# Fold the gMLP layer-norm gain and bias into the spatial gate, with changed staging, column table and sample-row store

A Trainium2 kernel in raw Bass, reviewed for correctness before it was run.

## The reference

~~~python
import jax, jax.numpy as jnp
from jax import lax
import numpy as np
D_MODEL = 1024
BATCH = 1
SEQ = 512
DEPTH = 1
DEC_BATCH = 1
DEC_SEQ = 32
PAST_LEN = 256
CHUNK = 64
GMLP_CHUNK = 128
GMLP_GROUPS = 8
WIDTH_A = D_MODEL
GMLP_HEAD = WIDTH_A // GMLP_GROUPS
WIDTH_B = D_MODEL
CONV_WIDTH = 3
D_FF = ((8 * D_MODEL // 3 + 255) // 256) * 256
EPS = 1e-6
SPLITS = (WIDTH_A, WIDTH_A, WIDTH_B, WIDTH_B, WIDTH_B, D_MODEL, D_MODEL)
IN_COLS = sum(SPLITS)
SPLIT_IDX = tuple(int(i) for i in np.cumsum(SPLITS)[:-1])
kernel_name = "hybrid_gmlp_shortconv_streaming_step"
def rmsnorm(x, g):
    xf = x.astype(jnp.float32)
    r = lax.rsqrt(jnp.mean(xf * xf, axis=-1, keepdims=True) + EPS)
    return (xf * r).astype(x.dtype) * g
def layernorm(x, g, b):
    xf = x.astype(jnp.float32)
    mu = jnp.mean(xf, axis=-1, keepdims=True)
    var = jnp.mean(jnp.square(xf - mu), axis=-1, keepdims=True)
    return ((xf - mu) * lax.rsqrt(var + EPS)).astype(x.dtype) * g + b
def spatial_gate(v, w_s, b_s):
    bsz, L, _ = v.shape
    n_chunks = -(-L // GMLP_CHUNK)
    pad = n_chunks * GMLP_CHUNK - L
    vp = jnp.pad(v, ((0, 0), (0, pad), (0, 0)))
    vr = vp.reshape(bsz, n_chunks, GMLP_CHUNK, GMLP_GROUPS, GMLP_HEAD)
    mask = jnp.tril(jnp.ones((GMLP_CHUNK, GMLP_CHUNK), dtype=bool))
    ws = jnp.where(mask[None], w_s, jnp.zeros_like(w_s))
    out = jnp.einsum('gij,bcjgd->bcigd', ws, vr) + b_s.T[None, None, :, :, None]
    return out.reshape(bsz, n_chunks * GMLP_CHUNK, WIDTH_A)[:, :L]
def mixer(xn, conv_prev, w_in, ln_g, ln_b, w_s, b_s, conv_w, w_pa, w_pb, w_o):
    z = xn @ w_in
    u_a, v_a, bg, cg, hh, ga, gb = jnp.split(z, SPLIT_IDX, axis=-1)
    u = jax.nn.gelu(u_a, approximate=False)
    v = layernorm(jax.nn.gelu(v_a, approximate=False), ln_g, ln_b)
    a = u * spatial_gate(v, w_s, b_s)
    L = xn.shape[1]
    xc = jnp.concatenate([conv_prev, cg * hh], axis=1)
    conv = conv_w[0] * xc[:, :L] + conv_w[1] * xc[:, 1:L + 1] + conv_w[2] * xc[:, 2:]
    bconv = bg * conv
    m = jax.nn.sigmoid(ga) * (a @ w_pa) + jax.nn.sigmoid(gb) * (bconv @ w_pb)
    return m @ w_o, xc[:, -(CONV_WIDTH - 1):], v
def swiglu(x, w_gate, w_up, w_down):
    return (jax.nn.silu(x @ w_gate) * (x @ w_up)) @ w_down
def trunk(x, conv_states, norm_mix, w_in, ln_g, ln_b, w_s, b_s, conv_w,
          w_pa, w_pb, w_o, norm_ffn, w_gate, w_up, w_down, norm_final):
    new_conv, new_v = [], []
    for l in range(DEPTH):
        mo, c_new, v_rows = mixer(rmsnorm(x, norm_mix[l]), conv_states[l], w_in[l], ln_g[l], ln_b[l],
                                  w_s[l], b_s[l], conv_w[l], w_pa[l], w_pb[l], w_o[l])
        x = x + mo
        x = x + swiglu(rmsnorm(x, norm_ffn[l]), w_gate[l], w_up[l], w_down[l])
        new_conv.append(c_new)
        new_v.append(v_rows)
    return rmsnorm(x, norm_final), jnp.stack(new_conv), jnp.stack(new_v)
def setup_inputs(seed: int = 0) -> dict:
    key = jax.random.key(seed)
    ks = jax.random.split(key, 20)
    f32 = jnp.float32
    def nrm(k, shape, scale):
        return jax.random.normal(k, shape, f32) * scale
    return {
        "x_prompt": nrm(ks[0], (BATCH, SEQ, D_MODEL), 1.0),
        "x_sample": nrm(ks[1], (DEC_BATCH, DEC_SEQ, D_MODEL), 1.0),
        "state_conv": nrm(ks[2], (DEPTH, DEC_BATCH, CONV_WIDTH - 1, WIDTH_B), 1.0),
        "norm_mix": 1.0 + nrm(ks[3], (DEPTH, D_MODEL), 0.02),
        "w_in": nrm(ks[4], (DEPTH, D_MODEL, IN_COLS), D_MODEL ** -0.5),
        "gmlp_ln_g": 1.0 + nrm(ks[5], (DEPTH, WIDTH_A), 0.02),
        "gmlp_ln_b": nrm(ks[6], (DEPTH, WIDTH_A), 0.02),
        "w_s": nrm(ks[7], (DEPTH, GMLP_GROUPS, GMLP_CHUNK, GMLP_CHUNK), GMLP_CHUNK ** -0.5),
        "b_s": 1.0 + nrm(ks[8], (DEPTH, GMLP_GROUPS, GMLP_CHUNK), 0.02),
        "conv_w": nrm(ks[9], (DEPTH, CONV_WIDTH, WIDTH_B), CONV_WIDTH ** -0.5),
        "w_pa": nrm(ks[10], (DEPTH, WIDTH_A, D_MODEL), WIDTH_A ** -0.5),
        "w_pb": nrm(ks[11], (DEPTH, WIDTH_B, D_MODEL), WIDTH_B ** -0.5),
        "w_o": nrm(ks[12], (DEPTH, D_MODEL, D_MODEL), 0.5 * D_MODEL ** -0.5),
        "norm_ffn": 1.0 + nrm(ks[13], (DEPTH, D_MODEL), 0.02),
        "w_gate": nrm(ks[14], (DEPTH, D_MODEL, D_FF), D_MODEL ** -0.5),
        "w_up": nrm(ks[15], (DEPTH, D_MODEL, D_FF), D_MODEL ** -0.5),
        "w_down": nrm(ks[16], (DEPTH, D_FF, D_MODEL), 0.5 * D_FF ** -0.5),
        "norm_final": 1.0 + nrm(ks[17], (D_MODEL,), 0.02),
    }
def reference(x_prompt, x_sample, state_conv, norm_mix, w_in, gmlp_ln_g, gmlp_ln_b, w_s, b_s,
              conv_w, w_pa, w_pb, w_o, norm_ffn, w_gate, w_up, w_down, norm_final):
    params = (norm_mix, w_in, gmlp_ln_g, gmlp_ln_b, w_s, b_s, conv_w,
              w_pa, w_pb, w_o, norm_ffn, w_gate, w_up, w_down, norm_final)
    zero_conv = jnp.zeros((DEPTH, x_prompt.shape[0], CONV_WIDTH - 1, WIDTH_B), dtype=x_prompt.dtype)
    y_prompt, new_conv_prompt, _ = trunk(x_prompt, zero_conv, *params)
    y_sample, new_conv_sample, new_gmlp_v_sample = trunk(x_sample, state_conv, *params)
    return (y_prompt, y_sample, new_conv_prompt, new_conv_sample, new_gmlp_v_sample)
_drawn_inputs = setup_inputs
def setup_inputs(seed=0):
    import zlib
    import numpy as np
    out = dict(_drawn_inputs(seed))
    spreads = {}
    factors = {'gmlp_ln_g': 20.011,
     'gmlp_ln_b': 20.207,
     'b_s': 21.651,
     'norm_ffn': 6.997,
     'norm_final': 23.437,
     'state_conv': 3.262}
    for name, (base, spread) in spreads.items():
        noise = np.random.default_rng([zlib.crc32(name.encode()), seed]).standard_normal(out[name].shape)
        drawn = base * np.exp(spread * noise) if base else spread * noise
        out[name] = __import__('jax').numpy.asarray(drawn.astype(out[name].dtype))
    for name, factor in factors.items():
        out[name] = (out[name] * factor).astype(out[name].dtype)
    return out
~~~

## The kernel before

This version passed the check below.

Parts that the change does not touch are left out, as marked.

~~~python
from contextlib import ExitStack
import concourse.bass as bass
from concourse import mybir
F32 = mybir.dt.float32
F32R = mybir.dt.float32r
ALU = mybir.AluOpType
ACT = mybir.ActivationFunctionType
P = 128
EPS = 1e-6
PHASES = {
    "v": (1, 4, 2),
    "mix": (4, 4, 2),
    "merge_a": (4, 2, 2),
    "merge_b": (4, 2, 2),
    "out": (2, 2, 2),
    "ffn_1": (6, 2, 2),
    "down_1": (4, 2, 1),
    "ffn_2": (5, 2, 2),
    "down_2": (4, 2, 1),
}
class Phase:
    def __init__(self, name, unit0, tile0, taken):
# ... lines 23 to 25 left out
        self.taken = taken
    def in_iter(self, pair, units):
        return sum(2 for s in range(units) if self.per_unit == 2 or s % 2 == pair)
    def unit(self, j, s):
        return self.unit0 + s + self.units * j
    def loads(self, j, s):
# ... lines 32 to 48 left out
def trunk_kernel(nc, x_prompt, x_sample, state_conv, norm_mix, w_in, ln_g, ln_b, w_s, b_s, conv_w,
                 w_pa, w_pb, w_o, norm_ffn, w_gate, w_up, w_down, norm_final,
                 y_prompt, y_sample, conv_prompt, conv_sample, v_sample):
    D = w_in.shape[1]
    NP, NS = x_prompt.shape[1], x_sample.shape[1]
    N = NP + NS
    HALF = N // 2
    KD = D // P
    NF = w_gate.shape[2] // P
    NF1 = 2 * PHASES["ffn_1"][0]
    NF2 = NF - NF1
    CH = NP // P
    ROWS = [P] * CH + [NS]
    UNIT = KD * 2 * P
    XC = N + 4
    CV = XC - 2
    POOL_V = 4
    ACT_Y = (1, 3)
    H1P = NP - HALF
    ph = make_phases()
    ctx = ExitStack()
    with ctx:
        start = (nc.sbuf_base + 63) // 64 * 64
        place = [start]
        def sb(name, shape, dt=F32, at=None):
            size = 4
# ... lines 75 to 84 left out
        act_hi, hi_at = sb("act_hi", [P, 3 * KD, N], F32R)
        act_lo, lo_at = sb("act_lo", [P, 3 * KD, N], F32R)
        XN, A0, B0, M0, H0 = 0, KD, 2 * KD, KD, KD
        resid, resid_at = sb("resid", [P, KD, N])
        tok, tok_at = sb("tok", [P, CH + 1, D])
        wsbs, wsbs_at = sb("wsbs", [P, 2, D])
        mixbuf, mixbuf_at = sb("mixbuf", [P, XC + 4 + (CH + 1) * P + P])
        ident, _ = sb("ident", [P, P])
        ones, _ = sb("ones", [P, P])
        rows48, _ = sb("rows48", [6 * KD, P])
        cols48, _ = sb("cols48", [P, 6 * KD])
        g1_cols, _ = sb("g1_cols", [P, KD])
        r_x, _ = sb("r_x", [P, N])
        r_x2, _ = sb("r_x2", [P, N])
        states, _ = sb("states", [P, 4, KD])
        states_out, _ = sb("states_out", [4 * KD, P])
        stats, _ = sb("stats", [P, CH + 1, 2, 6])
        meanvar, _ = sb("meanvar", [P, CH + 1, 2])
        sumsq, _ = sb("sumsq", [P, CH + 1])
        msq, _ = sb("msq", [P, CH + 1])
        root, _ = sb("root", [P, CH + 1])
        rstd, _ = sb("rstd", [P, CH + 1])
        newton, _ = sb("newton", [P, CH + 1])
        assert place[0] <= nc.sbuf_usable_end
        g1_rows, _ = sb("g1_rows", [KD, P], at=hi_at + A0 * N * 4)
        lng_all, _ = sb("lng_all", [P, D], at=hi_at + A0 * N * 4 + 4 * D)
        lnb_all, _ = sb("lnb_all", [P, D], at=hi_at + A0 * N * 4 + 8 * D)
        ws_in, _ = sb("ws_in", [P, KD, P], at=hi_at + A0 * N * 4 + 12 * D)
        r_diag_x, _ = sb("r_diag_x", [P, CH + 1, P], at=lo_at + A0 * N * 4)
        junk, _ = sb("junk", [P, D], at=lo_at + A0 * N * 4 + 8 * D)
        gelu_v, _ = sb("gelu_v", [P, 2, N], at=lo_at + A0 * N * 4 + 12 * D)
        gf_all, _ = sb("gf_all", [P, D], at=hi_at + (A0 + NF1) * N * 4)
        c_sb, _ = sb("c_sb", [P, 2, N], at=resid_at)
        u_sb, _ = sb("u_sb", [P, 2, N], at=resid_at + 8 * N)
        prod, _ = sb("prod", [P, N], at=resid_at + 16 * N)
        conv, _ = sb("conv", [P, 2, CV], at=resid_at + 20 * N)
        assert 20 * N + 8 * CV <= KD * N * 4
        m_a, _ = sb("m_a", [P, KD, N], at=tok_at)
        sq_sum, _ = sb("sq_sum", [P, N], at=tok_at)
        sq_one, _ = sb("sq_one", [P, N], at=tok_at + 4 * N)
        r_all, _ = sb("r_all", [P, N], at=tok_at + 8 * N)
# ... lines 126 to 138 left out
        ps_main = ctx.enter_context(nc.psum_tensor("ps_main", [P, 2, 2, 512], F32))
        ps_t = ctx.enter_context(nc.psum_tensor("ps_t", [P, 2, 512], F32))
        ps_g = ctx.enter_context(nc.psum_tensor("ps_g", [P, 2, 512], F32))
# ... lines 142 to 145 left out
        def sem(name):
            return ctx.enter_context(nc.semaphore(name))
# ... lines 148 to 182 left out
        gelu_done = sem("gelu_done")
        u_done = sem("u_done")
        sig_done = sem("sig_done")
        x_hi = sem("x_hi")
        x_ready = sem("x_ready")
        v_turned = sem("v_turned")
        v_in_tok = sem("v_in_tok")
        stats_done = sem("stats_done")
        v_centred = sem("v_centred")
        v_step = sem("v_step")
        v_ready = sem("v_ready")
        v_ready_dve = sem("v_ready_dve")
        staged_half = sem("staged_half")
        staged = sem("staged")
        gated = sem("gated")
        gate_out = sem("gate_out")
        b_ready = sem("b_ready")
        a_ready = sem("a_ready")
        states_copied = sem("states_copied")
        states_turned = sem("states_turned")
        states_ready = sem("states_ready")
# ... lines 204 to 232 left out
        def _(sp):
            def row_blocks(w, rows, n, width):
                return w[0, rows, bass.ds(width * n, width)].rearrange("(k p) n -> p k n", p=P)
            def slot_free(p, j, s):
                sp.wait_ge(raw_loaded[s % 2], 16)
                sp.wait_ge(lo_ready, p.unit(j, s) - 2)
            def load(p, j, s, w, n):
                slot_free(p, j, s)
                dst = w_raw[:, s % 2, :].rearrange("p (k n) -> p k n", k=KD)
                sp.dma_start(dst, row_blocks(w, slice(0, D), n, 2 * P)).then_inc(raw_loaded[s % 2], 16)
            def load_down(p, j, s, row, blocks):
                slot_free(p, j, s)
                dst = w_raw[:, s % 2, 0:blocks * P].rearrange("p (k n) -> p k n", k=blocks)
                src = row_blocks(w_down, slice(row, row + blocks * P), 2 * j + s, P)
                sp.dma_start(dst, src).then_inc(raw_loaded[s % 2], 16)
            def x_rows(c):
                return x_prompt[0, c * P:(c + 1) * P, :] if c < CH else x_sample[0]
            def load_x(c):
                sp.dma_start(tok[0:ROWS[c], c, :], x_rows(c)).then_inc(x_loaded[c], 16)
            V0, BG, CG, HH, GA, GB = (n * D // (2 * P) for n in range(1, 7))
            sp.dma_start(g1_rows[:], norm_mix[0].rearrange("(m c) -> m c", c=P)).then_inc(g1_loaded, 16)
# ... lines 254 to 256 left out
            for n, done in ((0, raw_loaded[0]), (1, first_loaded)):
                dst = w_raw[:, 0, n * UNIT // 2:(n + 1) * UNIT // 2].rearrange("p (k n) -> p k n", k=KD // 2)
                sp.dma_start(dst, row_blocks(w_in, slice(n * D // 2, (n + 1) * D // 2), V0, 2 * P)).then_inc(done, 16)
            load_x(3)
            load_x(4)
            pv = ph["v"]
            dst = w_raw[:, 1, :].rearrange("p (k n) -> p k n", k=KD)
            sp.dma_start(dst, row_blocks(w_in, slice(0, D), V0 + 1, 2 * P)).then_inc(raw_loaded[1], 16)
            r = 0
            for src, n in ((state_conv[0, 0].rearrange("w (m c) -> (w m) c", c=P), 2 * KD),
                           (conv_w[0].rearrange("w (m c) -> (w m) c", c=P), 3 * KD),
                           (norm_ffn[0].rearrange("(m c) -> m c", c=P), KD)):
                sp.dma_start(rows48[r:r + n, :], src).then_inc(rows_loaded, 16)
                r += n
            sp.dma_start(ws_in[:], w_s[0].rearrange("g i j -> i g j")).then_inc(ws_loaded, 16)
            sp.dma_start(bs_all[:].rearrange("p g i -> p (g i)"),
                         b_s.rearrange("a g i -> a (g i)").to_broadcast((P, D))).then_inc(bs_loaded, 16)
            sp.dma_start(lng_all[:], ln_g[0:1, :].to_broadcast((P, D))).then_inc(ln_loaded, 16)
            sp.dma_start(lnb_all[:], ln_b[0:1, :].to_broadcast((P, D))).then_inc(ln_loaded, 16)
            sp.wait_ge(first_lo, 2)
            sp.dma_start(w_raw[:, 0, :].rearrange("p (k n) -> p k n", k=KD),
                         row_blocks(w_in, slice(0, D), V0 + 2, 2 * P)).then_inc(raw_loaded[0], 16)
            load(pv, 0, 3, w_in, V0 + 3)
            with sp.Fori(0, 4) as j:
                for s, part in enumerate((CG, HH, BG, 0)):
                    load(ph["mix"], j, s, w_in, j + part)
            sp.wait_ge(v_ready_dve, CH + 1 - POOL_V)
            sp.dma_start(v_sample[0, 0], tok[0:NS, CH, :]).then_inc(v_stored, 16)
            with sp.Fori(0, 4) as j:
                load(ph["merge_a"], j, 0, w_in, j + GA)
                load(ph["merge_a"], j, 1, w_pa, j)
            sp.wait_ge(states_ready, 1)
            sp.dma_start(conv_prompt[0, 0].rearrange("w (m c) -> (w m) c", c=P),
                         states_out[0:2 * KD, :]).then_inc(stored, 16)
            sp.dma_start(conv_sample[0, 0].rearrange("w (m c) -> (w m) c", c=P),
                         states_out[2 * KD:4 * KD, :]).then_inc(stored, 16)
            with sp.Fori(0, 4) as j:
# ... lines 294 to 301 left out
            with sp.Fori(0, 4) as j:
                for s in range(2):
                    load_down(ph["down_1"], j, s, 0, NF1)
            sp.dma_start(gf_all[:], norm_final.rearrange("(a d) -> a d", a=1).to_broadcast((P, D))).then_inc(gf_loaded, 16)
            with sp.Fori(0, NF2 // 2) as j:
                load(ph["ffn_2"], j, 0, w_gate, j + NF1 // 2)
# ... lines 308 to 311 left out
            for c in range(CH + 1):
# ... lines 313 to 316 left out
                dst = y_prompt[0, c * P:(c + 1) * P, :] if c < CH else y_sample[0]
                sp.dma_start(dst, tok[0:ROWS[c], c, :]).then_inc(stored, 16)
            sp.wait_ge(v_stored, 16)
            sp.wait_ge(stored, 16 * (2 + CH + 1))
        @block.tensor
        def _(pe):
# ... lines 323 to 337 left out
            def pair_free(p, j, s, i):
                pair = p.pair(s, i)
                if p.name != "v" or s:
                    pe.wait_ge(dve_out[pair], p.out_before(j, s, i))
            def unit(p, j, s, x0, blocks=KD, ready=None, behind={}):
                pe.wait_ge(lo_ready, p.unit(j, s))
                for i in range(p.per_unit):
                    pair_free(p, j, s, i)
                    for h in range(2):
                        product_half(p, j, s, i, h, blocks, x0, 2 * P if p.per_unit == 2 else P,
                                     ready if i == 0 and s == 0 else None)
                        if (i, h) in behind:
                            behind[i, h]()
            def turn_blocks(out, src, rows):
                for m in range(KD):
                    last = pe.transpose(out[:, m, 0:rows], src[0:rows, m * P:(m + 1) * P], ident[0:rows, 0:rows])
                return last
            def turn_tokens(out, src):
                for c in range(CH + 1):
                    dst = out[0:P, 0, c * P:(c + 1) * P] if c < CH else out[0:NS, 1, 0:P]
# ... lines 358 to 367 left out
            pe.wait_ge(g1_loaded, 16)
            pe.transpose(ps_main[:, 1, 0, 0:KD], g1_rows[:, :], ident[0:KD, 0:KD]).then_inc(g1_turned, 1)
            for c in range(CH + 1):
                pe.wait_ge(x_loaded[c], 16)
                if c >= 3:
                    pe.wait_ge(x_ready, c - 2)
                turn_blocks(x_blocks[c], tok[:, c, :], ROWS[c]).then_inc(x_turned, 1)
            pv = ph["v"]
            pe.wait_ge(x_ready, 3)
# ... lines 377 to 384 left out
            product_half(pv, 0, 0, 1, 1, KD, XN, 2 * P)
            def turn_v(t):
                pe.wait_ge(gelu_done, t + 1)
                if t == 1:
                    pe.wait_ge(cols_ready, 1)
                if t == 2:
                    pe.wait_ge(ws_copied, 1)
                if t > 2:
                    pe.wait_ge(v_in_tok, t - 1)
                turn_tokens(ps_misc[t % 2], gelu_v[:, t % 2, :]).then_inc(v_turned, 1)
            for t in range(1, 2 * pv.units):
                s, i = divmod(t, 2)
                if i == 0:
                    pe.wait_ge(lo_ready, s)
                if t > 1:
                    pair_free(pv, 0, s, i)
                    for h in range(2):
                        product_half(pv, 0, s, i, h, KD, XN, 2 * P)
                turn_v(t - 1)
                if t == 1:
                    pe.wait_ge(rows_loaded, 48)
                    pe.wait_ge(rx_ready, 1)
                    pe.transpose(ps_g[:, 0, 0:6 * KD], rows48[:, :], ident[0:6 * KD, 0:6 * KD]).then_inc(rows_turned, 1)
                if t == 2:
                    pe.wait_ge(v_in_tok, 1)
                    pe.wait_ge(ws_loaded, 16)
                    for g in range(KD):
                        last = pe.transpose(ps_blocks[0][:, g, :], ws_in[:, g, :], ident[:, :])
                    last.then_inc(ws_turned, 1)
            def mix(j, behind={}):
                p = ph["mix"]
                def mix_positions(i):
                    g = 2 * j + i
                    pe.wait_ge(staged, g + 1)
                    if i == 1:
                        pe.wait_ge(gate_out, g)
                    for c in range(CH):
                        pe.matmul(ps_g[:, 0, c * P:(c + 1) * P], v_stage[:, c, :], ws_stage[:, :], start=True, stop=True)
                    pe.matmul(ps_g[:, 1, 0:NS], v_stage[0:NS, CH, :], ws_stage[0:NS, 0:NS],
                              start=True, stop=True).then_inc(gated, 1)
                unit(p, j, 0, XN, behind=behind)
                unit(p, j, 1, XN)
                unit(p, j, 2, XN)
                unit(p, j, 3, XN, behind={(0, 1): lambda: mix_positions(0), (1, 1): lambda: mix_positions(1)})
            mix(0, behind={(0, 0): lambda: turn_v(2 * pv.units - 1)})
            with pe.Fori(1, 4) as j:
                mix(j)
            pe.wait_ge(states_copied, KD)
            pe.transpose(ps_t[0:4 * KD, 0, 0:P], states[:].rearrange("p w m -> p (w m)"), ident[:, :]).then_inc(states_turned, 1)
            with pe.Fori(0, 4) as j:
                p = ph["merge_a"]
                unit(p, j, 0, XN)
                pe.wait_ge(a_ready, KD)
                unit(p, j, 1, A0)
            with pe.Fori(0, 4) as j:
                p = ph["merge_b"]
                unit(p, j, 0, XN)
                pe.wait_ge(b_ready, KD)
                unit(p, j, 1, B0)
            with pe.Fori(0, 2) as j:
                p = ph["out"]
                for s in range(2):
                    unit(p, j, s, M0, ready=lambda k, h: pe.wait_ge(m_ready, 2 * k + h + 1))
            def xg_there(k, h):
                pe.wait_ge(xg_ready, 2 * k + h + 1)
# ... lines 450 to 461 left out
            with pe.Fori(0, 4) as j:
                for s in range(2):
                    unit(ph["down_1"], j, s, H0, NF1, ready=lambda k, h: pe.wait_ge(h_ready, 2 * k + h + 1))
            with pe.Fori(0, NF2 // 2) as j:
                unit(ph["ffn_2"], j, 0, XN)
                unit(ph["ffn_2"], j, 1, XN)
            p = ph["down_2"]
            def down(j, s):
                unit(p, j, s, H0, NF2, ready=lambda k, h: pe.wait_ge(h_ready, 2 * NF1 + 2 * k + h + 1))
            def turn_y(j, s):
                pe.wait_ge(dve_out[s], p.out_before(j, s) + 2)
# ... lines 473 to 491 left out
        def _(act):
            def split_hi(p, j, s, norm=False):
                slot = (s + 1) % 2
                act.wait_ge(raw_loaded[slot], 16 * p.loads(j, s + 1))
                wait(act, tile_half, 2 * p.tile(j, s))
                if norm:
                    hi_times_norm(slot, range(KD)).then_inc(hi_ready, 1)
                else:
                    act.copy(w_hi[:, slot, :], w_raw[:, slot, :]).then_inc(hi_ready, 1)
            def hi_times_norm(slot, blocks):
                for k in blocks:
# ... lines 503 to 508 left out
            act.wait_ge(g1_turned, 1)
            act.copy(g1_cols[:], ps_main[:, 1, 0, 0:KD]).then_inc(g1_ready, 1)
            act.wait_ge(g1_ready, 1)
            def take_x(c):
                act.wait_ge(x_turned, c + 1)
                act.copy(act_hi[:, XN:XN + KD, c * P:c * P + ROWS[c]],
                         x_blocks[c][:, :, 0:ROWS[c]]).then_inc(x_hi, 1)
            def first_unit(n, loaded):
                act.wait_ge(loaded, 16)
# ... lines 518 to 536 left out
            p = ph["v"]
            for t in range(2 * p.units):
                s, i = divmod(t, 2)
                if i == 0:
                    split_hi(p, 0, s, norm=True)
                act.wait_ge(dve_out[i], p.out_before(0, s, i) + 2)
                act.activation(gelu_v[:, i, :], gelu_v[:, i, :], ACT.Gelu).then_inc(gelu_done, 1)
                if t == 1:
                    act.wait_ge(rows_turned, 1)
                    act.copy(cols48[:], ps_g[:, 0, 0:6 * KD]).then_inc(cols_ready, 1)
                if t == 2:
                    act.wait_ge(ws_turned, 1)
                    act.copy(ws_t[:], ps_blocks[0]).then_inc(ws_copied, 1)
            p = ph["mix"]
            def mix(j):
                split_hi(p, j, 0, norm=True)
                if isinstance(j, int):
                    act.wait_ge(msq_done, 2)
                    act.activation(root[:], msq[:], ACT.Sqrt).then_inc(root_done, 1)
# ... lines 556 to 570 left out
            act.wait_ge(states_turned, 1)
            act.copy(states_out[:], ps_t[0:4 * KD, 0, 0:P]).then_inc(states_ready, 1)
            with act.Fori(0, 4) as j:
                sigmoids(p, j)
# ... lines 575 to 606 left out
            p = ph["down_2"]
            def y_squares(j, s, first=False):
                act.wait_ge(dve_out[s], p.out_before(j, s) + 2)
                if not first:
                    act.wait_ge(ysum_done, 2 * j + s)
                act.activation(y_sq[:, s, :], x_last[:, s, :], ACT.Square).then_inc(ysq_done, 1)
            act.wait_ge(silu_done, NF)
            act.wait_ge(gate_out, KD)
            act.wait_ge(staged, KD)
            act.activation(root[:, 0:1], msq[:, 0:1], ACT.Sqrt).then_inc(root_done, 1)
# ... lines 617 to 632 left out
            for c in ACT_Y:
                act.activation(tok[:, c, :], tok[:, c, :], ACT.Copy, scale=rstd[:, c:c + 1]).then_inc(y_ready_act, 1)
        @block.vector
        def _(dve):
# ... lines 637 to 655 left out
            def split_lo(p, j, s, norm=False):
                slot = (s + 1) % 2
                dve.wait_ge(hi_ready, p.unit(j, s + 1))
                if norm:
                    lo_times_norm(slot, range(KD)).then_inc(lo_ready, 1)
                else:
                    dve.tensor_tensor(w_lo[:, slot, :], w_raw[:, slot, :], fbits(w_hi[:, slot, :]),
                                      ALU.subtract).then_inc(lo_ready, 1)
            def lo_times_norm(slot, blocks):
                for k in blocks:
# ... lines 666 to 675 left out
            def done(p, j, s, i, h=1):
                dve.wait_ge(tile_half, 2 * p.tile(j, s, i) + h + 1)
            def take_x(c):
                dve.wait_ge(x_hi, c + 1)
                cols = slice(c * P, c * P + ROWS[c])
                dve.tensor_tensor(act_lo[:, XN:XN + KD, cols], x_blocks[c][:, :, 0:ROWS[c]],
                                  fbits(act_hi[:, XN:XN + KD, cols]), ALU.subtract).then_inc(x_ready, 1)
            def first_unit(n):
                dve.wait_ge(first_hi, n + 1)
# ... lines 685 to 698 left out
            dve.wait_ge(squares_done, CH + 2)
            dve.tensor_scalar(msq[:], sumsq[:], 1.0 / D, EPS, ALU.mult, ALU.add).then_inc(msq_done, 1)
            inverse_root(1)
            diagonals(r_diag_x, x_diag)
            split_lo(ph["v"], 0, 0, norm=True)
            dve.wait_ge(rx_spread, 1)
            dve.tensor_copy(r_x[:, 0:NP], ps_g[:, 0, :])
            dve.tensor_copy(r_x[:, NP:N], ps_g[:, 1, 0:NS]).then_inc(rx_ready, 1)
            dve.wait_ge(rx_ready, 1)
            dve.tensor_tensor(r_x2[:], r_x[:], r_x[:], ALU.mult).then_inc(rx_ready, 1)
            dve.wait_ge(rx_ready, 2)
            p = ph["v"]
            def take_v(t):
                dve.wait_ge(v_turned, t + 1)
                dve.tensor_copy(tok[:, 0:CH, t * P:(t + 1) * P],
                                ps_misc[t % 2][:, 0, :].rearrange("p (c n) -> p c n", c=CH))
                dve.tensor_copy(tok[0:NS, CH, t * P:(t + 1) * P], ps_misc[t % 2][0:NS, 1, 0:P]).then_inc(v_in_tok, 1)
            def v_stats(part):
                dve.wait_ge(v_in_tok, KD // 2 * (part + 1))
                for c in range(CH + 1):
                    n = ROWS[c]
# ... lines 720 to 735 left out
            take_times_r(mix, 0, 0, 0, c_sb[:, 0, :], r_x2)
            v_stats(1)
            dve.wait_ge(stats_done, 2)
            dve.wait_ge(pads_ready, 2)
            for c in range(CH + 1):
                last = dve.bn_aggr(meanvar[0:ROWS[c], c, :], stats[0:ROWS[c], c, :, :])
            link(last)
            dve.tensor_scalar(msq[:], meanvar[:, :, 1], EPS, None, ALU.add).then_inc(msq_done, 1)
            inverse_root(2)
            for c in range(POOL_V):
                n = ROWS[c]
                dve.tensor_scalar(tok[0:n, c, :], tok[0:n, c, :], meanvar[0:n, c, 0:1], rstd[0:n, c:c + 1],
                                  ALU.subtract, ALU.mult).then_inc(v_centred, 1)
            take_times_r(mix, 0, 0, 1, c_sb[:, 1, :], r_x2)
            dve.wait_ge(ln_loaded, 32)
            for c in range(POOL_V, CH + 1):
                n = ROWS[c]
                v = tok[0:n, c, :]
                link(dve.scalar_tensor_tensor(v, v, meanvar[0:n, c, 0:1], lng_all[0:n, :], ALU.subtract, ALU.mult))
                dve.scalar_tensor_tensor(v, v, rstd[0:n, c:c + 1], lnb_all[0:n, :],
                                         ALU.mult, ALU.add).then_inc(v_ready_dve, 1)
            p = mix
            def split_block(x, block, signal):
                link(dve.tensor_copy(act_hi[:, block, :], x))
                dve.tensor_tensor(act_lo[:, block, :], x, fbits(act_hi[:, block, :]), ALU.subtract).then_inc(signal, 1)
            def col(n, m):
                return cols48[:, bass.ds(n * KD + m, 1)]
            def convolve(j, i):
                m = 2 * j + i
                dve.tensor_copy(xc[:, NP + 2:NP + 4], cols48[:, 0:2 * KD].rearrange("p (w m) -> p w m", w=2)[:, :, m])
                done(p, j, 1, i)
                dve.wait_ge(dve_out[i], p.out_before(j, 1, i))
                c = c_sb[:, i, :]
                dve.tensor_tensor(xc[:, 2:2 + HALF], c[:, 0:HALF], psum_half(p, 1, i, 0), ALU.mult)
                dve.tensor_tensor(xc[:, 2 + HALF:2 + NP], c[:, HALF:NP], psum_half(p, 1, i, 1, 0, H1P), ALU.mult)
                dve.tensor_tensor(xc[:, NP + 4:N + 4], c[:, NP:N], psum_half(p, 1, i, 1, H1P),
                                  ALU.mult).then_inc(dve_out[i], 2)
                dve.wait_ge(dve_out[i], p.out_before(j, 2, i))
                dve.tensor_copy(states[:, 0:2, m], xc[:, NP:NP + 2])
                dve.tensor_copy(states[:, 2:4, m], xc[:, N + 2:N + 4]).then_inc(states_copied, 1)
                y = conv[:, i, :]
                link(dve.tensor_scalar(y, xc[:, 0:CV], col(2, m), None, ALU.mult))
# ... lines 778 to 790 left out
                split_block(prod[:], B0 + 2 * j + i, b_ready)
            def gate_u(j, i):
                g = 2 * j + i
                if i:
                    dve.wait_ge(a_ready, g)
                else:
                    dve.wait_ge(b_ready, g + 2)
                dve.wait_ge(gated, g + 1)
                bias = bs_all[:, g, :]
                dve.tensor_tensor(prod[:, 0:NP].rearrange("p (c n) -> p c n", c=CH),
                                  ps_g[:, 0, :].rearrange("p (c n) -> p c n", c=CH),
                                  bias.rearrange("p (a n) -> p a n", a=1).to_broadcast((P, CH, P)), ALU.add)
                dve.tensor_tensor(prod[:, NP:N], ps_g[:, 1, 0:NS], bias[:, 0:NS], ALU.add).then_inc(gate_out, 1)
                dve.wait_ge(gate_out, g + 1)
                dve.wait_ge(u_done, g + 1)
                link(dve.tensor_tensor(prod[:], prod[:], u_sb[:, i, :], ALU.mult))
                split_block(prod[:], A0 + g, a_ready)
            dve.wait_ge(bs_loaded, 16)
            dve.wait_ge(cols_ready, 1)
            before = steps[0]
            per_pass = 14
            def mixers(j, first=False, last=False):
                loop(j, 0, before, per_pass)
                if not first:
                    take_times_r(p, j, 0, 0, c_sb[:, 0, :], r_x2)
                    take_times_r(p, j, 0, 1, c_sb[:, 1, :], r_x2)
                split_lo(p, j, 1, norm=True)
                convolve(j, 0)
                convolve(j, 1)
                split_lo(p, j, 2, norm=True)
                times_b(j, 0)
                times_b(j, 1)
                split_lo(p, j, 3, norm=True)
                for i in range(2):
                    take_times_r(p, j, 3, i, u_sb[:, i, :], r_x)
                    gate_u(j, i)
                split_lo(p, j + 1, 0, norm=not last)
            mixers(0, first=True)
            with dve.Fori(1, 3) as j:
                mixers(j)
            mixers(3, last=True)
            steps[0] = before + 4 * per_pass
            p = ph["merge_a"]
            dve.wait_ge(staged, KD)
            dve.wait_ge(v_stored, 16)
            dve.wait_ge(a_ready, KD)
            with dve.Fori(0, 4) as j:
                take_times_r(p, j, 0, 0, sig[:, 0, :], r_x)
                take_times_r(p, j, 0, 1, sig[:, 1, :], r_x)
                split_lo(p, j, 1, norm=True)
                for i in range(2):
                    done(p, j, 1, i)
                    dve.wait_ge(sig_done, 2 * j + i + 1)
                    dve.tensor_tensor(halves(m_a[:, 2 * j + i, :]), halves(sig[:, i, :]),
# ... lines 845 to 848 left out
            per_pass = 8
            def merge_b(j, first=False, last=False):
                loop(j, 0, before, per_pass)
                if not first:
# ... lines 853 to 856 left out
                for i in range(2):
                    dve.wait_ge(sig_done, KD + 2 * j + i + 1)
                    for h in range(2):
# ... lines 860 to 866 left out
                        dve.tensor_tensor(act_lo[:, block, cols], x, fbits(act_hi[:, block, cols]),
                                          ALU.subtract).then_inc(m_ready, 1)
                split_lo(p, j + 1, 0)
            merge_b(0, first=True)
# ... lines 871 to 878 left out
            with dve.Fori(0, 2) as j:
                loop(j, 0, before, per_pass)
                for s in range(2):
                    if s:
                        split_lo(p, j, s)
                    for i in range(2):
                        m = 4 * j + 2 * s + i
                        for h in range(2):
                            cols = slice(h * HALF, (h + 1) * HALF)
                            x, hi, lo = (t[:, m, cols] for t in (resid, act_hi, act_lo))
                            done(p, j, s, i, h)
                            dve.tensor_tensor(x, x, psum_half(p, s, i, h), ALU.add).then_inc(dve_out[i], 1)
                            dve.wait_ge(dve_out[i], p.out_before(j, s, i) + h + 1)
                            link(dve.tensor_scalar(hi, x, col(5, m), None, ALU.mult))
                            dve.scalar_tensor_tensor(lo, x, col(5, m), fbits(hi), ALU.mult,
                                                     ALU.subtract).then_inc(xg_ready, 1)
                split_lo(p, j + 1, 0)
            steps[0] = before + 2 * per_pass
            dve.wait_ge(sums_turned, 1)
            dve.tensor_scalar(msq[:, 0:CH], ps_t[:, 0, 0:CH], 1.0 / D, EPS, ALU.mult, ALU.add)
            dve.tensor_scalar(msq[0:NS, CH:CH + 1], ps_t[0:NS, 0, CH:CH + 1], 1.0 / D, EPS,
                              ALU.mult, ALU.add).then_inc(msq_done, 1)
            inverse_root(3)
            diagonals(r_diag, diag_ready)
            dve.wait_ge(r_turned, 1)
            dve.tensor_copy(r_all[:, 0:NP], ps_g[:, 0, :])
            dve.tensor_copy(r_all[:, NP:N], ps_g[:, 1, 0:NS]).then_inc(r_ready, 1)
            dve.wait_ge(r_ready, 1)
            def hidden(p, j, f0):
# ... lines 908 to 912 left out
                for i in range(2):
                    block = H0 + 2 * j + i
                    for h in range(2):
# ... lines 916 to 924 left out
                        dve.tensor_tensor(act_lo[:, block, cols], x, fbits(act_hi[:, block, cols]),
                                          ALU.subtract).then_inc(h_ready, 1)
                split_lo(p, j + 1, 0)
            p = ph["ffn_1"]
# ... lines 929 to 935 left out
            with dve.Fori(0, 4) as j:
                for s in range(2):
# ... lines 938 to 940 left out
                    done(p, j, s, 0)
                    dve.tensor_tensor(x, x, ps_main[:, s, :, 0:HALF], ALU.add).then_inc(dve_out[s], 2)
                split_lo(p, j + 1, 0)
            p = ph["ffn_2"]
# ... lines 945 to 949 left out
            p = ph["down_2"]
            def take_x2(j, s, first=False):
                if not first:
                    dve.wait_ge(ysq_done, 2 * j + s - 1)
                for h in range(2):
                    cols = slice(h * HALF, (h + 1) * HALF)
                    done(p, j, s, 0, h)
                    dve.tensor_tensor(x_last[:, s, cols], resid[:, 2 * j + s, cols], psum_half(p, s, 0, h),
                                      ALU.add).then_inc(dve_out[s], 1)
            def take_y(j, s):
                m = 2 * j + s
# ... lines 961 to 987 left out
            dve.tensor_scalar(msq[0:NS, CH:CH + 1], sums[0:NS, CH:CH + 1], 1.0 / D, EPS,
                              ALU.mult, ALU.add).then_inc(msq_done, 1)
            inverse_root(5, last=rstd_ready)
            for c in range(CH + 1):
# ... lines 992 to 996 left out
        def _(pool):
            pool.memset(sumsq[:], 1.0).then_inc(stats_set, 1)
            pool.memset(msq[:], 1.0).then_inc(stats_set, 1)
            pool.memset(root[:], 1.0).then_inc(stats_set, 1)
            pool.memset(rstd[:], 1.0).then_inc(stats_set, 1)
            pool.memset(ident[:], 0.0).then_inc(zero_set, 1)
            pool.memset(ones[:], 1.0).then_inc(consts_ready, 1)
            pool.wait_ge(zero_set, 1)
            pool.affine_select(out=ident[:], in_=ident[:], compare_op=ALU.not_equal, fill=1.0, base=0,
                               pattern=[[-1, P]], channel_multiplier=1).then_inc(consts_ready, 1)
            pool.memset(meanvar[:], 1.0).then_inc(pads_ready, 1)
            pool.memset(xc[:, 0:2], 0.0).then_inc(pads_ready, 1)
            pool.wait_ge(ws_copied, 1)
            pool.affine_select(out=ws_t[:], in_=ws_t[:], compare_op=ALU.is_ge, fill=0.0, base=0,
                               pattern=[[0, KD], [1, P]], channel_multiplier=-1).then_inc(ws_ready, 1)
            pool.wait_ge(ln_loaded, 32)
            for c in range(POOL_V):
                n = ROWS[c]
                pool.wait_ge(v_centred, c + 1)
                pool.tensor_tensor(tok[0:n, c, :], tok[0:n, c, :], lng_all[0:n, :], ALU.mult).then_inc(v_step, 1)
                pool.wait_ge(v_step, c + 1)
                pool.tensor_tensor(tok[0:n, c, :], tok[0:n, c, :], lnb_all[0:n, :], ALU.add).then_inc(v_ready, 1)
            def stage(g):
                pool.tensor_copy(v_stage[:, 0:CH, :], tok[:, 0:CH, bass.ds(P * g, P)])
                pool.tensor_copy(v_stage[0:NS, CH, :], tok[0:NS, CH, bass.ds(P * g, P)])
                pool.tensor_copy(ws_stage[:], ws_t[:, g, :]).then_inc(staged, 1)
            pool.wait_ge(v_ready, POOL_V)
            pool.wait_ge(v_ready_dve, CH + 1 - POOL_V)
            pool.wait_ge(ws_ready, 1)
            stage(0)
            with pool.Fori(1, KD) as g:
                pool.wait_ge(gated, g)
                pool.wait_ge(staged, g)
                stage(g)
            pool.wait_ge(a_ready, KD)
            pool.wait_ge(b_ready, KD)
            pool.tensor_tensor(resid[:], fbits(act_hi[:, XN:XN + KD, :]), fbits(act_lo[:, XN:XN + KD, :]),
                               ALU.add).then_inc(resid_ready, 1)
            p = ph["out"]
            pool.wait_ge(m_ready, 2 * KD)
            pool.memset(sq_sum[:], 0.0).then_inc(sum_done, 1)
            def add_square(j, s, i):
# ... lines 1039 to 1042 left out
                pool.wait_ge(sq_done, m + 1)
                pool.tensor_tensor(sq_sum[:], sq_sum[:], sq_one[:], ALU.add).then_inc(sum_done, 1)
            with pool.Fori(0, 2) as j:
                for s in range(2):
                    for i in range(2):
                        add_square(j, s, i)
            pool.wait_ge(gate_out, KD)
            pool.memset(y_sum[:], 0.0).then_inc(ysum_done, 1)
            def add_y(m, slot):
                pool.wait_ge(ysq_done, m + 1)
                pool.wait_ge(ysum_done, m + 1)
                pool.tensor_tensor(y_sum[:], y_sum[:], y_sq[:, slot, :], ALU.add).then_inc(ysum_done, 1)
            with pool.Fori(0, 3) as j:
                add_y(2 * j, 0)
                add_y(2 * j + 1, 1)
            add_y(KD - 2, 0)
INS = ["x_prompt", "x_sample", "state_conv", "norm_mix", "w_in", "gmlp_ln_g", "gmlp_ln_b", "w_s", "b_s",
       "conv_w", "w_pa", "w_pb", "w_o", "norm_ffn", "w_gate", "w_up", "w_down", "norm_final"]
def kernel(**inputs):
# ... lines 1062 to 1067 left out
    for name in INS:
        a = _np.ascontiguousarray(inputs[name])
        arrays[f"in_{name}_dram"] = a
        args.append(nc.dram_tensor(f"in_{name}_dram", a.shape, _mybir.dt.from_np(a.dtype), kind="ExternalInput").ap())
    xp, xs, st = (inputs[n].shape for n in ("x_prompt", "x_sample", "state_conv"))
    outs = [xp, xs, (st[0], xp[0]) + tuple(st[2:]), st, (st[0],) + tuple(xs)]
    for i, shape in enumerate(outs):
        args.append(nc.dram_tensor(f"out_{i}_dram", tuple(shape), _mybir.dt.float32, kind="ExternalOutput").ap())
# ... lines 1076 to 1079 left out
~~~

## The change

The change stops applying the layer-norm gain and bias to all 544 token rows. The tokens are only centred and scaled. The gain then enters the gate as a per-partition multiplier on the mixed result, and the bias enters as `ln_b` times the row sums of the masked `w_s`, added once into `bs_all`. The row sums come from two ones-matmuls into `ps_t`, and gain and bias columns join the existing row-to-column transpose as rows 48 to 63. Only the 32 sample rows still get the explicit gain and bias, in a separate `v_out` buffer that is stored midway through the mix loads; this takes eight elementwise passes off GpSimd.

~~~diff
--- before.py
+++ after.py
@@ -61,9 +61,8 @@
     ROWS = [P] * CH + [NS]
     UNIT = KD * 2 * P
     XC = N + 4
     CV = XC - 2
-    POOL_V = 4
     ACT_Y = (1, 3)
     H1P = NP - HALF
     ph = make_phases()
     ctx = ExitStack()
@@ -90,10 +89,10 @@
         wsbs, wsbs_at = sb("wsbs", [P, 2, D])
         mixbuf, mixbuf_at = sb("mixbuf", [P, XC + 4 + (CH + 1) * P + P])
         ident, _ = sb("ident", [P, P])
         ones, _ = sb("ones", [P, P])
-        rows48, _ = sb("rows48", [6 * KD, P])
-        cols48, _ = sb("cols48", [P, 6 * KD])
+        rows64, _ = sb("rows64", [8 * KD, P])
+        cols64, _ = sb("cols64", [P, 8 * KD])
         g1_cols, _ = sb("g1_cols", [P, KD])
         r_x, _ = sb("r_x", [P, N])
         r_x2, _ = sb("r_x2", [P, N])
         states, _ = sb("states", [P, 4, KD])
@@ -106,14 +105,15 @@
         rstd, _ = sb("rstd", [P, CH + 1])
         newton, _ = sb("newton", [P, CH + 1])
         assert place[0] <= nc.sbuf_usable_end
         g1_rows, _ = sb("g1_rows", [KD, P], at=hi_at + A0 * N * 4)
-        lng_all, _ = sb("lng_all", [P, D], at=hi_at + A0 * N * 4 + 4 * D)
-        lnb_all, _ = sb("lnb_all", [P, D], at=hi_at + A0 * N * 4 + 8 * D)
+        lng_rows, _ = sb("lng_rows", [NS, D], at=hi_at + A0 * N * 4 + 4 * D)
+        lnb_rows, _ = sb("lnb_rows", [NS, D], at=hi_at + A0 * N * 4 + 8 * D)
         ws_in, _ = sb("ws_in", [P, KD, P], at=hi_at + A0 * N * 4 + 12 * D)
         r_diag_x, _ = sb("r_diag_x", [P, CH + 1, P], at=lo_at + A0 * N * 4)
         junk, _ = sb("junk", [P, D], at=lo_at + A0 * N * 4 + 8 * D)
         gelu_v, _ = sb("gelu_v", [P, 2, N], at=lo_at + A0 * N * 4 + 12 * D)
+        v_out, _ = sb("v_out", [NS, D], at=lo_at + A0 * N * 4 + 12 * D)
         gf_all, _ = sb("gf_all", [P, D], at=hi_at + (A0 + NF1) * N * 4)
         c_sb, _ = sb("c_sb", [P, 2, N], at=resid_at)
         u_sb, _ = sb("u_sb", [P, 2, N], at=resid_at + 8 * N)
         prod, _ = sb("prod", [P, N], at=resid_at + 16 * N)
@@ -188,11 +188,11 @@
         v_turned = sem("v_turned")
         v_in_tok = sem("v_in_tok")
         stats_done = sem("stats_done")
         v_centred = sem("v_centred")
-        v_step = sem("v_step")
-        v_ready = sem("v_ready")
-        v_ready_dve = sem("v_ready_dve")
+        v_rows = sem("v_rows")
+        ws_summed = sem("ws_summed")
+        bias_ready = sem("bias_ready")
         staged_half = sem("staged_half")
         staged = sem("staged")
         gated = sem("gated")
         gate_out = sem("gate_out")
@@ -264,25 +264,33 @@
             sp.dma_start(dst, row_blocks(w_in, slice(0, D), V0 + 1, 2 * P)).then_inc(raw_loaded[1], 16)
             r = 0
             for src, n in ((state_conv[0, 0].rearrange("w (m c) -> (w m) c", c=P), 2 * KD),
                            (conv_w[0].rearrange("w (m c) -> (w m) c", c=P), 3 * KD),
-                           (norm_ffn[0].rearrange("(m c) -> m c", c=P), KD)):
-                sp.dma_start(rows48[r:r + n, :], src).then_inc(rows_loaded, 16)
+                           (norm_ffn[0].rearrange("(m c) -> m c", c=P), KD),
+                           (ln_g[0].rearrange("(m c) -> m c", c=P), KD),
+                           (ln_b[0].rearrange("(m c) -> m c", c=P), KD)):
+                sp.dma_start(rows64[r:r + n, :], src).then_inc(rows_loaded, 16)
                 r += n
             sp.dma_start(ws_in[:], w_s[0].rearrange("g i j -> i g j")).then_inc(ws_loaded, 16)
             sp.dma_start(bs_all[:].rearrange("p g i -> p (g i)"),
                          b_s.rearrange("a g i -> a (g i)").to_broadcast((P, D))).then_inc(bs_loaded, 16)
-            sp.dma_start(lng_all[:], ln_g[0:1, :].to_broadcast((P, D))).then_inc(ln_loaded, 16)
-            sp.dma_start(lnb_all[:], ln_b[0:1, :].to_broadcast((P, D))).then_inc(ln_loaded, 16)
+            sp.dma_start(lng_rows[:], ln_g[0:1, :].to_broadcast((NS, D))).then_inc(ln_loaded, 16)
+            sp.dma_start(lnb_rows[:], ln_b[0:1, :].to_broadcast((NS, D))).then_inc(ln_loaded, 16)
             sp.wait_ge(first_lo, 2)
             sp.dma_start(w_raw[:, 0, :].rearrange("p (k n) -> p k n", k=KD),
                          row_blocks(w_in, slice(0, D), V0 + 2, 2 * P)).then_inc(raw_loaded[0], 16)
             load(pv, 0, 3, w_in, V0 + 3)
-            with sp.Fori(0, 4) as j:
+            for s, part in enumerate((CG, HH, BG, 0)):
+                load(ph["mix"], 0, s, w_in, part)
+            load(ph["mix"], 1, 0, w_in, 1 + CG)
+            load(ph["mix"], 1, 1, w_in, 1 + HH)
+            sp.wait_ge(v_rows, 2)
+            sp.dma_start(v_sample[0, 0], v_out[:]).then_inc(v_stored, 16)
+            load(ph["mix"], 1, 2, w_in, 1 + BG)
+            load(ph["mix"], 1, 3, w_in, 1)
+            with sp.Fori(2, 4) as j:
                 for s, part in enumerate((CG, HH, BG, 0)):
                     load(ph["mix"], j, s, w_in, j + part)
-            sp.wait_ge(v_ready_dve, CH + 1 - POOL_V)
-            sp.dma_start(v_sample[0, 0], tok[0:NS, CH, :]).then_inc(v_stored, 16)
             with sp.Fori(0, 4) as j:
                 load(ph["merge_a"], j, 0, w_in, j + GA)
                 load(ph["merge_a"], j, 1, w_pa, j)
             sp.wait_ge(states_ready, 1)
@@ -401,18 +409,25 @@
                     for h in range(2):
                         product_half(pv, 0, s, i, h, KD, XN, 2 * P)
                 turn_v(t - 1)
                 if t == 1:
-                    pe.wait_ge(rows_loaded, 48)
+                    pe.wait_ge(rows_loaded, 80)
                     pe.wait_ge(rx_ready, 1)
-                    pe.transpose(ps_g[:, 0, 0:6 * KD], rows48[:, :], ident[0:6 * KD, 0:6 * KD]).then_inc(rows_turned, 1)
+                    pe.transpose(ps_g[:, 0, 0:8 * KD], rows64[:, :], ident[0:8 * KD, 0:8 * KD]).then_inc(rows_turned, 1)
                 if t == 2:
                     pe.wait_ge(v_in_tok, 1)
                     pe.wait_ge(ws_loaded, 16)
                     for g in range(KD):
                         last = pe.transpose(ps_blocks[0][:, g, :], ws_in[:, g, :], ident[:, :])
                     last.then_inc(ws_turned, 1)
-            def mix(j, behind={}):
+            def sum_positions():
+                pe.wait_ge(ws_ready, 1)
+                pe.wait_ge(v_in_tok, KD - 1)
+                for b in range(2):
+                    last = pe.matmul(ps_t[:, b, :], ones[:, :], ws_t[:, b * KD // 2:(b + 1) * KD // 2, :].rearrange("p g i -> p (g i)"),
+                                     start=True, stop=True)
+                last.then_inc(ws_summed, 1)
+            def mix(j, behind={}, behind_2={}):
                 p = ph["mix"]
                 def mix_positions(i):
                     g = 2 * j + i
                     pe.wait_ge(staged, g + 1)
@@ -423,13 +438,14 @@
                     pe.matmul(ps_g[:, 1, 0:NS], v_stage[0:NS, CH, :], ws_stage[0:NS, 0:NS],
                               start=True, stop=True).then_inc(gated, 1)
                 unit(p, j, 0, XN, behind=behind)
                 unit(p, j, 1, XN)
-                unit(p, j, 2, XN)
+                unit(p, j, 2, XN, behind=behind_2)
                 unit(p, j, 3, XN, behind={(0, 1): lambda: mix_positions(0), (1, 1): lambda: mix_positions(1)})
-            mix(0, behind={(0, 0): lambda: turn_v(2 * pv.units - 1)})
+            mix(0, behind={(0, 0): lambda: turn_v(2 * pv.units - 1)}, behind_2={(0, 0): sum_positions})
             with pe.Fori(1, 4) as j:
                 mix(j)
+            pe.wait_ge(bias_ready, KD)
             pe.wait_ge(states_copied, KD)
             pe.transpose(ps_t[0:4 * KD, 0, 0:P], states[:].rearrange("p w m -> p (w m)"), ident[:, :]).then_inc(states_turned, 1)
             with pe.Fori(0, 4) as j:
                 p = ph["merge_a"]
@@ -542,9 +558,9 @@
                 act.wait_ge(dve_out[i], p.out_before(0, s, i) + 2)
                 act.activation(gelu_v[:, i, :], gelu_v[:, i, :], ACT.Gelu).then_inc(gelu_done, 1)
                 if t == 1:
                     act.wait_ge(rows_turned, 1)
-                    act.copy(cols48[:], ps_g[:, 0, 0:6 * KD]).then_inc(cols_ready, 1)
+                    act.copy(cols64[:], ps_g[:, 0, 0:8 * KD]).then_inc(cols_ready, 1)
                 if t == 2:
                     act.wait_ge(ws_turned, 1)
                     act.copy(ws_t[:], ps_blocks[0]).then_inc(ws_copied, 1)
             p = ph["mix"]
@@ -741,29 +757,34 @@
                 last = dve.bn_aggr(meanvar[0:ROWS[c], c, :], stats[0:ROWS[c], c, :, :])
             link(last)
             dve.tensor_scalar(msq[:], meanvar[:, :, 1], EPS, None, ALU.add).then_inc(msq_done, 1)
             inverse_root(2)
-            for c in range(POOL_V):
+            for c in range(CH + 1):
                 n = ROWS[c]
                 dve.tensor_scalar(tok[0:n, c, :], tok[0:n, c, :], meanvar[0:n, c, 0:1], rstd[0:n, c:c + 1],
                                   ALU.subtract, ALU.mult).then_inc(v_centred, 1)
             take_times_r(mix, 0, 0, 1, c_sb[:, 1, :], r_x2)
-            dve.wait_ge(ln_loaded, 32)
-            for c in range(POOL_V, CH + 1):
-                n = ROWS[c]
-                v = tok[0:n, c, :]
-                link(dve.scalar_tensor_tensor(v, v, meanvar[0:n, c, 0:1], lng_all[0:n, :], ALU.subtract, ALU.mult))
-                dve.scalar_tensor_tensor(v, v, rstd[0:n, c:c + 1], lnb_all[0:n, :],
-                                         ALU.mult, ALU.add).then_inc(v_ready_dve, 1)
+            def sample_rows():
+                dve.wait_ge(ln_loaded, 32)
+                dve.wait_ge(v_centred, CH + 1)
+                dve.tensor_tensor(v_out[:], tok[0:NS, CH, :], lng_rows[:], ALU.mult).then_inc(v_rows, 1)
+                dve.wait_ge(v_rows, 1)
+                dve.tensor_tensor(v_out[:], v_out[:], lnb_rows[:], ALU.add).then_inc(v_rows, 1)
+            def add_bias():
+                dve.wait_ge(ws_summed, 1)
+                for g in range(KD):
+                    dve.scalar_tensor_tensor(bs_all[:, g, :], ps_blocks[0][:, g, :], cols64[:, 7 * KD + g:7 * KD + g + 1],
+                                             bs_all[:, g, :], ALU.mult, ALU.add).then_inc(bias_ready, 1)
+                dve.wait_ge(bias_ready, KD)
             p = mix
             def split_block(x, block, signal):
                 link(dve.tensor_copy(act_hi[:, block, :], x))
                 dve.tensor_tensor(act_lo[:, block, :], x, fbits(act_hi[:, block, :]), ALU.subtract).then_inc(signal, 1)
             def col(n, m):
-                return cols48[:, bass.ds(n * KD + m, 1)]
+                return cols64[:, bass.ds(n * KD + m, 1)]
             def convolve(j, i):
                 m = 2 * j + i
-                dve.tensor_copy(xc[:, NP + 2:NP + 4], cols48[:, 0:2 * KD].rearrange("p (w m) -> p w m", w=2)[:, :, m])
+                dve.tensor_copy(xc[:, NP + 2:NP + 4], cols64[:, 0:2 * KD].rearrange("p (w m) -> p w m", w=2)[:, :, m])
                 done(p, j, 1, i)
                 dve.wait_ge(dve_out[i], p.out_before(j, 1, i))
                 c = c_sb[:, i, :]
                 dve.tensor_tensor(xc[:, 2:2 + HALF], c[:, 0:HALF], psum_half(p, 1, i, 0), ALU.mult)
@@ -796,12 +817,14 @@
                 else:
                     dve.wait_ge(b_ready, g + 2)
                 dve.wait_ge(gated, g + 1)
                 bias = bs_all[:, g, :]
-                dve.tensor_tensor(prod[:, 0:NP].rearrange("p (c n) -> p c n", c=CH),
-                                  ps_g[:, 0, :].rearrange("p (c n) -> p c n", c=CH),
-                                  bias.rearrange("p (a n) -> p a n", a=1).to_broadcast((P, CH, P)), ALU.add)
-                dve.tensor_tensor(prod[:, NP:N], ps_g[:, 1, 0:NS], bias[:, 0:NS], ALU.add).then_inc(gate_out, 1)
+                dve.scalar_tensor_tensor(prod[:, 0:NP].rearrange("p (c n) -> p c n", c=CH),
+                                         ps_g[:, 0, :].rearrange("p (c n) -> p c n", c=CH), col(6, g),
+                                         bias.rearrange("p (a n) -> p a n", a=1).to_broadcast((P, CH, P)),
+                                         ALU.mult, ALU.add)
+                dve.scalar_tensor_tensor(prod[:, NP:N], ps_g[:, 1, 0:NS], col(6, g), bias[:, 0:NS],
+                                         ALU.mult, ALU.add).then_inc(gate_out, 1)
                 dve.wait_ge(gate_out, g + 1)
                 dve.wait_ge(u_done, g + 1)
                 link(dve.tensor_tensor(prod[:], prod[:], u_sb[:, i, :], ALU.mult))
                 split_block(prod[:], A0 + g, a_ready)
@@ -820,8 +843,13 @@
                 split_lo(p, j, 2, norm=True)
                 times_b(j, 0)
                 times_b(j, 1)
                 split_lo(p, j, 3, norm=True)
+                if first:
+                    sample_rows()
+                    add_bias()
+                else:
+                    dve.wait_ge(v_stored, 16)
                 for i in range(2):
                     take_times_r(p, j, 3, i, u_sb[:, i, :], r_x)
                     gate_u(j, i)
                 split_lo(p, j + 1, 0, norm=not last)
@@ -831,9 +859,8 @@
             mixers(3, last=True)
             steps[0] = before + 4 * per_pass
             p = ph["merge_a"]
             dve.wait_ge(staged, KD)
-            dve.wait_ge(v_stored, 16)
             dve.wait_ge(a_ready, KD)
             with dve.Fori(0, 4) as j:
                 take_times_r(p, j, 0, 0, sig[:, 0, :], r_x)
                 take_times_r(p, j, 0, 1, sig[:, 1, :], r_x)
@@ -1008,21 +1035,13 @@
             pool.memset(xc[:, 0:2], 0.0).then_inc(pads_ready, 1)
             pool.wait_ge(ws_copied, 1)
             pool.affine_select(out=ws_t[:], in_=ws_t[:], compare_op=ALU.is_ge, fill=0.0, base=0,
                                pattern=[[0, KD], [1, P]], channel_multiplier=-1).then_inc(ws_ready, 1)
-            pool.wait_ge(ln_loaded, 32)
-            for c in range(POOL_V):
-                n = ROWS[c]
-                pool.wait_ge(v_centred, c + 1)
-                pool.tensor_tensor(tok[0:n, c, :], tok[0:n, c, :], lng_all[0:n, :], ALU.mult).then_inc(v_step, 1)
-                pool.wait_ge(v_step, c + 1)
-                pool.tensor_tensor(tok[0:n, c, :], tok[0:n, c, :], lnb_all[0:n, :], ALU.add).then_inc(v_ready, 1)
             def stage(g):
                 pool.tensor_copy(v_stage[:, 0:CH, :], tok[:, 0:CH, bass.ds(P * g, P)])
                 pool.tensor_copy(v_stage[0:NS, CH, :], tok[0:NS, CH, bass.ds(P * g, P)])
                 pool.tensor_copy(ws_stage[:], ws_t[:, g, :]).then_inc(staged, 1)
-            pool.wait_ge(v_ready, POOL_V)
-            pool.wait_ge(v_ready_dve, CH + 1 - POOL_V)
+            pool.wait_ge(v_centred, CH + 1)
             pool.wait_ge(ws_ready, 1)
             stage(0)
             with pool.Fori(1, KD) as g:
                 pool.wait_ge(gated, g)
~~~

## The check

The check is the build for the chip, then a run in the instruction-level simulator with its race detector on. The run must end, and the outputs must be finite and agree with the reference within bounds. The ways it can end:

A. it passes
B. a data race: two accesses to the same memory (SBUF, PSUM or DRAM) that nothing orders, a PSUM bank conflict among them
C. a semaphore race: a wait that different increments can meet, or an increment or clear that is not ordered with a wait and can change what the wait sees
D. deadlock or hang: instructions wait on each other for ever, whether the build finds the cycle, the simulator stops, or the run times out
E. NaN or inf turns up in an output or on the way
F. wrong values: finite, but they differ from the reference by more than the check allows
G. a read of memory that was never written or still holds another tile's data, or an access out of bounds
H. the build refuses the kernel: no space, an operand or instruction that the hardware rules do not allow, or a check of the builder such as low-precision accumulation
I. the chip stops the program with an error

## The review, before the run

**Algebra.** `mix_positions` yields [d, i] per group, so gain and bias are per-partition scalars. `col(6, g)` and column `7 * KD + g` match the order in `rows64`: 16 + 24 + 8 + 8 + 8 = 64 rows. `ws_t` is [j, g, i], masked to i >= j, so `ones` as the stationary operand gives the row sum on every partition. For sample positions i < 32 the mask leaves only j < 32, so `bias[:, 0:NS]` is also right under zero padding.

**v_out over gelu_v and act_lo (least trusted place).** `v_out` occupies bytes 12288 to 16384 of the A0 area of `act_lo`.
- Earlier use: `take_v(7)` waits for `v_turned` at 8, so the PE has finished with `gelu_v` before DVE writes.
- Later use: blocks are 2176 bytes, so `v_out` meets blocks 5, 6 and 7. Pass 0 writes blocks 0 and 1 only (bytes 0 to 4352). Every later pass runs `dve.wait_ge(v_stored, 16)` before `gate_u`.

**lng_rows and lnb_rows in act_hi.** `lng_rows` is bytes 4096 to 8192, and block 1 (2176 to 4352) clips it in pass 0. It is read in `sample_rows`, and `dve.wait_ge(v_rows, 1)` follows that read before any `gate_u`. `lnb_rows` starts at 8192 and is first hit by block 3 in pass 1, after `v_stored`, which implies `v_rows` at 2. The DMA writes are ordered by `ln_loaded` at 32.

**ps_t.** The last prior user is `turn_v(6)`. `pe.wait_ge(v_in_tok, KD - 1)` means `take_v(6)` has read it; `turn_v(7)` goes to `ps_g`. Each matmul fills one 512-column bank. DVE reads after `ws_summed`. The next PE write is the states transpose, behind `pe.wait_ge(bias_ready, KD)`. No two engines meet in a bank. The `ps_blocks[0]` definition is not shown, but the `v_in_tok` and `ws_copied` waits fit `ps_t`.

**bs_all and tok.** `bs_all` waits for `bs_loaded`, is updated in place one group at a time, and `bias_ready` at 8 precedes `gate_u`. Pool now waits for `v_centred` at 5, matching `CH + 1` increments. `tok` is no longer a DMA source, so removing the `v_stored` wait before `merge_a` is sound; `staged` at 8 still covers Pool's reads.

**SP order and deadlock.** Mix unit (j, s) is number 4 + 4j + s. Before the `v_rows` wait SP issues units 4 to 9, and unit 9 needs `lo_ready` at 7, supplied by `split_lo(p, 0, 2)`. DVE then splits unit 8, already requested, and reaches `sample_rows`. Unit 9, needed at the end of pass 0, is requested too. Units 10 and 11 follow the store. DVE needs `v_stored` only in pass 1. `sum_positions` sits inside unit (0, 2), before the tiles that `times_b` needs, and its waits were met earlier. No cycle.

**Counts.** `rows_loaded` is 5 × 16 = 80, waited for in full. `v_rows` is 2, `ws_summed` 1, `bias_ready` 8, each from one engine. The new helpers do not use `link`, so `per_pass = 14` holds. The removed link came before `before = steps[0]`, which adjusts.

**Operands.** `scalar_tensor_tensor` has one PSUM tensor input, an SBUF pointer scalar and an SBUF second input, which the Trainium skill's PSUM page allows (at most one VectorE tensor input from PSUM). The broadcast needs two free dimensions. Dynamic `col(5, m)` is already used with this instruction. fp32 N = 512 fits one bank.

**Space and leftover names.** `cols64` adds 64 bytes per partition. The visible tensors and inferred weight buffers come to roughly 212,400 bytes of about 212,992, so space is tight but probably holds; the allocator body is hidden. A stale name in a hidden line would stop the build, but the visible uses are all renamed.

**Numerics and initialisation.** Only summation order changes. The matmuls write all 128 partitions of both banks, and `v_out` is fully written before the store.

Chances: A 86, B 4, C 1, D 2, E 1, F 2, G 1, H 3, I 0.
Forecast: A.

## The result

The version passed the check. It also gave the right result on a Trainium2 chip.

## Why

The version passed, and a chip run also gave the right result. No earlier try and no run with a part left out is shown. The orderings below are read from the code, and each slip named is not run.

**Place of the sample store.** Mix unit (j, s) is number 4 + 4j + s, and `slot_free` waits for `lo_ready` at that number minus 2. `split_lo(p, j, s)` splits the following unit.

In DVE's pass 0, `split_lo(p, j, 3, norm=True)` needs unit 8 and stands before `sample_rows()`, which raises `v_rows`. SP requests units 8 and 9 before `sp.wait_ge(v_rows, 2)`. If the store stood before unit 8, SP would wait for `v_rows` while DVE, earlier in its own code, waited for unit 8.

The old place after all mix loads would fail in the other direction. Unit 15 needs `lo_ready` at 13, which DVE gives at the end of pass 1, by `split_lo(p, j + 1, 0, norm=not last)`. That stands after the new `dve.wait_ge(v_stored, 16)` in the same pass. SP would wait at unit 15 for DVE, and DVE would wait for a store that SP had not reached.

**`v_out` in the A0 area of `act_lo`.** It covers bytes 12288 to 16384 of that area, over the old `gelu_v`.
- DVE passes `v_stats(1)`, which waits for `v_in_tok` at 8. All eight turns have then been read out, so PE has finished with `gelu_v`.
- Blocks of 2176 bytes put `v_out` under groups 5 to 7, first written in pass 2. The `v_stored` wait in pass 1 already stands in front.

**`lng_rows` and `lnb_rows` in `act_hi`.** Group 1, in pass 0, writes bytes 2176 to 4352 and meets `lng_rows` from 4096. `dve.wait_ge(v_rows, 1)` shows that the multiply has finished reading it. Group 3, in pass 1, is the first to meet `lnb_rows` at 8192. `v_stored` implies `v_rows` at 2, so the add has finished by then.

**`ps_t`.** `pe.wait_ge(v_in_tok, KD - 1)` waits for 7, so `take_v(6)` has been read out. This wait looks redundant too: `unit` has already waited for `lo_ready` at 6, which DVE gives by `split_lo(p, j, 1, norm=True)` in pass 0, after the `v_in_tok` wait at 8 in `v_stats(1)`. DVE reads after `ws_summed`.

The next PE write shown to `ps_t` is the states transpose, behind `pe.wait_ge(bias_ready, KD)`. `states_copied` at 8 already implies this, because DVE passes its own `bias_ready` wait in pass 0. The PE wait looks redundant.

**`bs_all`.** `add_bias` updates it in place and ends with `dve.wait_ge(bias_ready, KD)`. That wait orders the later reads in `gate_u` on the same engine. `bs_loaded` is waited for before the passes begin.

**`tok`.** It is no longer the source of the `v_sample` store. Pool's copies are covered by `dve.wait_ge(staged, KD)` before `merge_a`, and DVE's own read by `v_rows`.

**Algebra.** The mixed result has the channel on partitions, so gain and bias are column scalars. The bias term is `ln_b` times the masked row sum of `w_s`. For sample positions below 32 the mask keeps only the first 32 columns, so the full row sum is still right.

**Not settled.** The definitions of `ps_misc`, `ps_blocks` and `bs_all`, and much of the allocator, are left out. The right outputs fit `ps_blocks[0]` being a view of `ps_t`, but no printed line says so. The margin of the numerical check and the free space left are not shown.

## On a chip

A simulator pass leaves timing-dependent effects open. The Trainium skill's VectorE page reports stale same-engine reads on silicon where no semaphore stands between two operations, and here the code places `v_rows`, `v_centred` and `bias_ready` waits at those points. The reported chip result was right, but how many runs it covers is not shown.

## The review in hindsight

The forecast was right. The deciding step was the SP order count: "unit 9 needs `lo_ready` at 7, supplied by `split_lo(p, 0, 2)`", followed by the remark that unit 8 is requested before DVE reaches `sample_rows`. That rules out the cycle most likely to stop the kernel. The byte count of `v_out` against 2176-byte blocks closed the other main risk.

There are three small flaws. "Only summation order changes" is too narrow: the gain is now applied after the sum and the bias goes through row sums, so the roundings also fall in different places. For the states transpose the review rests on `pe.wait_ge(bias_ready, KD)` alone, although `states_copied` already implies it through DVE's order. The remark that `tok` is no longer a DMA source holds for the sample-row store alone, since SP still stores `y_prompt` and `y_sample` from `tok` at the end. None of these affects the outcome.

The place named as least trusted, `v_out`, was less tight than the store's position. The overlap starts in pass 2 and the wait stands in pass 1, whereas the store had to fall between two bounds in SP's order.

## What to carry to other kernels

When a store moves within an in-order load stream, number the loads and find the earliest and latest place for it: the loads its producer needs first must stand before it, and loads that wait on work behind its completion must stand after it. When a buffer is laid over space that a loop fills piece by piece, compute which trip first touches each byte and check that the releasing wait stands before that first write. When a gain and bias move past a matmul, check that they are constant along the contracted axis and that masking or padding gives the same row sums.
